# A change to a kernel

A Trainium2 kernel in Tile for eight cores. Each change is traced through the code before it is run; then its result is given, and at the end why.

## The inputs

From the reference program:

~~~python
D_MODEL = 1024
BATCH = 1
SEQ = 512
DEPTH = 2
N_MIXERS = 2
N_META = 16
N_S5_LAYERS = (DEPTH + N_MIXERS - 1) // N_MIXERS
N_ATTN_LAYERS = DEPTH // N_MIXERS
S5_GROUP = 16
S5_GROUPS = D_MODEL // S5_GROUP
S5_STATE = 64
DT_MIN = 1e-3
DT_MAX = 1e-1
DA_HEADS = 8
DA_HEAD_DIM = D_MODEL // DA_HEADS // 2
DA_V_DIM = 2 * DA_HEAD_DIM
ROPE_THETA = 10000.0
Q_BLOCK = 128
D_FF = 256 * ((int(8 * D_MODEL / 3) + 255) // 256)
CONV_WIDTH = 3
EPS = 1e-6
kernel_name = "hybrid_s5_diffattn_convffn"
~~~

The reference program's inputs, by name, type and shape, before any split over the cores:

~~~text
x: bfloat16 [1, 512, 1024]
meta_tokens: bfloat16 [16, 1024]
norm_mix_gain: bfloat16 [2, 1024]
norm_ffn_gain: bfloat16 [2, 1024]
s5_a_re: bfloat16 [1, 64, 64]
s5_a_im: bfloat16 [1, 64, 64]
s5_log_dt: bfloat16 [1, 64]
s5_b_re: bfloat16 [1, 64, 64, 16]
s5_b_im: bfloat16 [1, 64, 64, 16]
s5_c_re: bfloat16 [1, 64, 16, 64]
s5_c_im: bfloat16 [1, 64, 16, 64]
s5_d: bfloat16 [1, 1024]
s5_w_glu: bfloat16 [1, 1024, 2048]
s5_b_glu: bfloat16 [1, 2048]
attn_w_qkv: bfloat16 [1, 1024, 3072]
attn_lambda: bfloat16 [1, 4, 64]
attn_subln_gain: bfloat16 [1, 128]
attn_w_o: bfloat16 [1, 1024, 1024]
ffn_w_up: bfloat16 [2, 1024, 5632]
ffn_conv_w: bfloat16 [2, 3, 5632]
ffn_conv_b: bfloat16 [2, 5632]
ffn_w_down: bfloat16 [2, 2816, 1024]
final_norm_gain: bfloat16 [1024]
~~~

## The kernel

This version passes the check below. Parts that the changes do not touch are left out, as marked.

~~~python
import math
import numpy as np
import concourse.bass as bass
from concourse import mybir
BF = mybir.dt.bfloat16
F32 = mybir.dt.float32
ALU = mybir.AluOpType
ACT = mybir.ActivationFunctionType
AX = mybir.AxisListType
ALLC = ("core_a", "core_b", "hbm")
G8 = [list(range(8))]
L = 528
EPS = 1e-6
LAMBDA_INIT = 0.8 - 0.6 * math.exp(-0.3 * 1)
TAUS = list(range(8, -1, -1)) + list(range(1, 9))
NT = len(TAUS)
TWO_PI = 6.2831845
MAGIC = 12582912.0
JS = [(0, 128), (128, 128), (256, 96)]
CH0 = [(0, 272), (272, 256)]
CH1 = [(14, 258), (272, 256)]
KT = [(0, 68), (68, 68), (136, 68), (204, 68), (272, 128), (400, 128)]
NKT = [2, 3, 4, 5, 6]
QT = [(14, 86), (100, 86), (186, 86), (272, 128), (400, 128)]
# ... lines 25 to 42 left out
def _const_tables():
    p = np.arange(128)
    ident = np.eye(128, dtype=np.float32)
    perm = np.zeros((128, 128), np.float32)
# ... lines 47 to 62 left out
    ph = np.stack(
# ... lines 64 to 69 left out
        axis=1,
    )
    kk = np.tile(np.arange(66, dtype=np.float32)[None, :], (128, 1))
    f32c = np.concatenate([tau, ph, kk], axis=1).astype(np.float32)
    return bfc, f32c, rope.astype(np.float32)
def kernel(tc, ins, outs):
    import contextlib
    import ml_dtypes
    nc = tc.nc
    V, S, P, T, D = nc.vector, nc.scalar, nc.gpsimd, nc.tensor, nc.sync
    out = outs[0]
    bfc_np, f32c_np, rope_np = _const_tables()
    bfc_d = nc.inline_tensor(bfc_np.astype(ml_dtypes.bfloat16), name="bfc")
    f32c_d = nc.inline_tensor(f32c_np, name="f32c")
# ... lines 84 to 91 stand in the diff
        hall = pt([128, 8, L], BF, "hall")
        oall = zall
# ... lines 94 to 103 stand in the diff
        def bcast(dst, src, pattern="R p f -> S p R f"):
            r = next(sem_it)
            inc = cc.remote_dma_broadcast_einops(dst, src, remote_sem=r, repeat=pattern)
            cc.wait_inc(r, inc, acquire=[dst])
        s5es = contextlib.ExitStack()
        s5p = s5es.enter_context(tc.sbuf_pool(name="s5p", bufs=1))
        def st(shape, dt, name):
            return s5p.tile(shape, dt, name=name)
        S.preload_act_table_set("natural_log_exp_and_others")
        rr = st([8, 4, 128], BF, "rr")
        D.dma_start(out=rr[:, 0, 0:64], in_=ins["s5_a_re"][0])
        D.dma_start(out=rr[:, 1, 0:64], in_=ins["s5_a_im"][0])
        ldt = st([128, 8], BF, "ldt")
        D.dma_start(out=ldt[:], in_=ins["s5_log_dt"][0].partition_broadcast(128))
        bfc = pt([128, 576], BF, "bfcs")
        D.dma_start(out=bfc[:], in_=bfc_d[:, :])
        ident, swp, perm, mask = bfc[:, 0:128], bfc[:, 64:192], bfc[:, 192:320], bfc[:, 320:576]
        f32c = st([128, NT + 4 + 66], F32, "f32cs")
        D.dma_start(out=f32c[:], in_=f32c_d[:, :])
        dgn = st([8, 2, 16], BF, "dgn")
        D.dma_start(out=dgn[:, 0, :], in_=ins["s5_d"][0].rearrange("(g c) -> g c", g=8))
        D.dma_start(out=dgn[:, 1, :], in_=ins["norm_mix_gain"][0].rearrange("(g c) -> g c", g=8))
# ... lines 126 to 129 left out
        D.dma_start(out=xt[2:66], in_=ins["x"][0].rearrange("(k t) c -> k t c", t=8))
        D.dma_start(out=xt[0:2], in_=ins["meta_tokens"][:, :].rearrange("(k t) c -> k t c", t=8))
# ... lines 132 to 146 left out
        D.dma_start(out=rb[2:4, :], in_=ins["norm_ffn_gain"][:, :])
        D.dma_start(out=rb[4:5, :], in_=ins["norm_mix_gain"][1:2, :])
        D.dma_start(out=rb[5:6, :], in_=ins["attn_subln_gain"][:, :])
# ... lines 150 to 158 left out
        wup, wdn = [], []
# ... lines 160 to 179 left out
        wqkv = pt([128, 8, 3, 128], BF, "wqkv")
        wo = pt([128, 8, 128], BF, "wo")
        fgb = pt([128, 128], BF, "fgb")
# ... lines 183 to 200 left out
        vt = st([128, 8, 15, 16], BF, "vt")
        P.memset(vt[:, :, 8:15, :], 0.0)
        r1 = st([128, 2, 8, 67], BF, "r1")
# ... lines 204 to 208 left out
        def rpow(o, i):
            P.tensor_tensor(out=o, in0=i, in1=nhalf[0 : o.shape[0], 0 : o.shape[1]], op=ALU.pow)
        def outer(eng, o, coef, mat, n, ng):
            eng.tensor_mul(
                out=o,
                in0=coef.unsqueeze(3).to_broadcast([128, ng, n, 16]),
                in1=mat.unsqueeze(2).to_broadcast([128, ng, n, 16]),
            )
        V.tensor_copy(out=rr[:, 0:2, 64:128], in_=rr[:, 0:2, 0:64])
# ... lines 218 to 221 left out
        pra = ps.tile([128, 4, 8], BF, name="mm")
# ... lines 223 to 226 left out
        V.tensor_copy(out=pa[:], in_=pra[:])
        dt_ = st([128, 8], F32, "dt_")
        S.activation(out=dt_[:], in_=ldt[:], func=ACT.Exp)
        ld = st([128, 8], F32, "ld")
        V.tensor_mul(out=ld[:], in0=lr, in1=dt_[:])
        mag = st([128, 8, NT], F32, "mag")
        taub = tau.unsqueeze(1).to_broadcast([128, 8, NT])
        V.tensor_mul(out=mag[:], in0=ld[:].unsqueeze(2).to_broadcast([128, 8, NT]), in1=taub)
        S.activation(out=mag[:], in_=mag[:], func=ACT.Exp)
# ... lines 236 to 243 left out
        V.tensor_mul(out=ya[:], in0=y1[:].unsqueeze(2).to_broadcast([128, 8, NT]), in1=taub)
# ... lines 245 to 253 left out
        pw = st([128, 2, 8, NT], F32, "pw")
        S.activation(out=pw[:], in_=yt[:], func=ACT.Sin, scale=TWO_PI)
# ... lines 256 to 263 left out
        V.tensor_scalar(out=y8[:], in0=y1[:], scalar1=8.0, scalar2=None, op0=ALU.mult)
        den = st([128, 8], F32, "den")
        den2 = st([128, 8], F32, "den2")
        V.tensor_mul(out=den[:], in0=lr, in1=lr)
        frac(V, V, y8[:], y8r[:])
        V.tensor_mul(out=den2[:], in0=li, in1=li)
        V.tensor_add(out=den[:], in0=den[:], in1=den2[:])
        yk = st([128, 8, 66], F32, "yk")
        ykr = st([128, 8, 66], F32, "ykr")
# ... lines 273 to 277 left out
        V.reciprocal(out=den[:], in_=den[:])
        ee = st([128, 2, 8], F32, "ee")
        V.tensor_mul(out=ee[:], in0=pa[:, 0:2], in1=den[:].unsqueeze(1).to_broadcast([128, 2, 8]))
        pbd = ps.tile([128, 2, 8, 16], F32, name="mm")
        for h in range(2):
            T.matmul(
                out=pbd[h * 64 : h * 64 + 64].rearrange("p i g c -> p (i g c)"),
                lhsT=ident[0:64, 0:64],
# ... lines 286 to 289 left out
        bf = st([128, 2, 8, 16], F32, "bf")
        S.copy(out=bf[:], in_=pbd[:])
        V.tensor_mul(out=pw[:], in0=pw[:], in1=mag[:].unsqueeze(1).to_broadcast([128, 2, 8, NT]))
        dl = st([128, 2, 8, 8], F32, "dl")
        V.tensor_sub(out=dl[:], in0=pw[:, :, :, 0:8], in1=pw[:, :, :, 1:9])
        gt = st([128, 2, 2, 8, 8], F32, "gt")
        for i in range(2):
            V.tensor_mul(
                out=gt[:, i], in0=dl[:], in1=ee[:, i].unsqueeze(1).unsqueeze(3).to_broadcast([128, 2, 8, 8])
            )
        gg_ = st([128, 2, 8, 8], F32, "gg_")
# ... lines 301 to 321 stand in the diff
        ct = st([128, 2, 128], F32, "ct")
        for i in range(2):
            S.activation(out=ct[:, i], in_=pc[i][:], func=ACT.Copy, scale=ph[:, 3:4])
        crs, cis = (ct[:, i].rearrange("p (g c) -> p g c", g=8) for i in range(2))
        e0 = st([128, 8, 16], BF, "e0")
        S.copy(out=e0[0:64], in_=crs[0:64])
        S.copy(out=e0[64:128], in_=cis[64:128])
        xg = st([66, 8, 8, 16], BF, "xg")
        S.copy(out=xg[:].rearrange("k g t c -> k t g c"), in_=xt[:].rearrange("k t (g c) -> k t g c", g=8))
# ... lines 331 to 339 stand in the diff
            T.transpose(pw_[:, g], vt[:, g, 0:8, :].rearrange("p j c -> p (j c)"), ident)
        rot = st([128, 2, 8, 66], F32, "rot")
        S.activation(out=rot[:, 1], in_=yk[:], func=ACT.Sin, scale=ph[:, 2:3])
        S.activation(out=rot[:, 0], in_=yk[:], func=ACT.Sin, scale=TWO_PI / 2.0)
# ... lines 344 to 361 stand in the diff
            T.matmul(out=ptp[:, g], lhsT=ident, rhs=dgb[:, g], start=True, stop=False, skip_group_check=True)
            for t in range(8):
                T.matmul(
                    out=ptp[:, g, t * 16 : t * 16 + 16],
                    lhsT=vt[:, g, 7 - t : 15 - t, :].rearrange("p j c -> p (j c)"),
                    rhs=e0[:, g, :],
                    start=False,
                    stop=t == 7,
                    skip_group_check=True,
                )
        rhl = st([66, 2, 8, 16], BF, "rhl")
        rstb = rst[:].unsqueeze(2).to_broadcast([66, 8, 16])
        V.tensor_copy(out=rhl[:, 0], in_=rstb)
        V.tensor_sub(out=rhl[:, 1], in0=rstb, in1=rhl[:, 0])
        prs = ps.tile([128, 66], F32, name="mm")
        for i in range(2):
            T.matmul(
                out=prs[:], lhsT=rhl[:, i].rearrange("k t c -> k (t c)"), rhs=ident[0:66, 0:66],
                start=i == 0, stop=i == 1,
# ... lines 381 to 386 stand in the diff
        for c, n in enumerate([34, 32]):
            S.copy(out=dec[c][:], in_=m8.unsqueeze(2).to_broadcast([128, 8, n]))
            S.activation(out=dec[c][:, :, 0:1], in_=dec[c][:, :, 0:1], func=ACT.Copy, scale=0.0)
        for h in range(2):
            S.copy(out=toep[:, 4 * h : 4 * h + 4], in_=ptp[:, 4 * h : 4 * h + 4])
        S.preload_act_table_set("gelu_apprx_tanh_and_others")
        rs = [st([128, 8, 34], F32, "rs0"), st([128, 8, 32], F32, "rs1")]
        zt = [st([34, 8, 8, 16], BF, "zt0"), st([32, 8, 8, 16], BF, "zt1")]
        zT = [st([128, 272], BF, "zT0"), st([128, 256], BF, "zT1")]
# ... lines 396 to 402 stand in the diff
                    T.matmul(
                        out=pvv[i][:, g, 0:kn], lhsT=wt[:, g, 64 * i : 64 * i + 128], rhs=u_, start=True, stop=True
                    )
            return pvv
        def s5_scan(c, pvv):
            k0, kn = CK[c]
            u1 = s5p.tile([128, 8, 34], F32, name=f"u1{c}")
            u2 = s5p.tile([128, 8, 34], F32, name=f"u2{c}")
            V.tensor_mul(out=u1[:, :, 0:kn], in0=pvv[0][:, :, 0:kn], in1=rot[:, 0, :, k0 : k0 + kn])
            V.tensor_mul(out=u2[:, :, 0:kn], in0=pvv[1][:, :, 0:kn], in1=rot[:, 1, :, k0 : k0 + kn])
            uu = st([128, 8, kn], F32, f"uu{c}")
            V.tensor_add(out=uu[:], in0=u1[:, :, 0:kn], in1=u2[:, :, 0:kn])
# ... lines 415 to 418 left out
            V.tensor_tensor_scan(
# ... lines 420 to 423 left out
                op0=ALU.mult,
                op1=ALU.add,
            )
            for i in range(2):
                V.tensor_mul(
                    out=r1[:, i, :, k0 + 1 : k0 + 1 + kn], in0=rs[c][:], in1=rot[:, i, :, k0 : k0 + kn]
                )
        def s5_toep(c):
            k0, kn = CK[c]
            py = pb.tile([128, 8, 128], F32, name="big")
            for g in range(8):
                T.matmul(
                    out=py[0:kn, g], lhsT=U[:, g, k0 : k0 + kn], rhs=toep[:, g], start=g % 4 == 0, stop=False,
                    skip_group_check=True,
                )
# ... lines 439 to 455 stand in the diff
                    func=ACT.Gelu_apprx_tanh,
                )
        def s5_send(c):
            k0, kn = CK[c]
            pz = ps.tile([128, 8, 34], BF, name="mm")
            for t in range(8):
                T.transpose(pz[:, t, 0:kn], zt[c][:, t].rearrange("k g c -> k (g c)"), ident[0:kn, 0:kn])
            V.tensor_copy(out=zT[c][:].rearrange("p (k t) -> p t k", t=8), in_=pz[:, :, 0:kn])
            t0, n = CH0[c]
            bcast(zall[:, :, t0 : t0 + n], zT[c][:])
        prb = ps.tile([128, 7, 8], BF, name="mm")
        T.transpose(prb[:, 6, 0:6], rb[0:6, :], ident[0:6, 0:6])
        for j, (o, sz) in enumerate(JS):
            for v in range(2):
                T.transpose(prb[0:sz, j * 2 + v], rc[:, v, o : o + sz], ident[0:8, 0:8])
        pv = pt([128, 8], F32, "pv")
        cw = pt([128, 3, 2, 8], F32, "cw")
        S.copy(out=pv[:, 0:6], in_=prb[:, 6, 0:6])
        S.copy(out=cw[:, 0:2], in_=prb[:, 0:4].rearrange("p (j v) e -> p j v e", v=2))
        S.copy(out=cw[0:96, 2], in_=prb[0:96, 4:6])
        hb = pt([128, 1], F32, "hb")
        S.activation(out=hb[:], in_=pv[:, 1:2], func=ACT.Copy, scale=0.5)
        sg = pt([128, 1], F32, "sg")
        S.activation(out=sg[:], in_=pv[:, 5:6], func=ACT.Copy, scale=float(1.0 - LAMBDA_INIT))
        pvA = s5_in(0)
        psw = pb.tile([128, 2, 512], F32, name="big")
# ... lines 482 to 493 left out
        hg = pt([128, L], F32, "hg")
        ph0 = ps.tile([128, 8, 66], BF, name="mm")
        for t in range(8):
            T.transpose(ph0[:, t], xt[:, t, :], ident[0:66, 0:66])
        S.copy(out=h0[:].rearrange("p (k t) -> p t k", t=8), in_=ph0[:])
# ... lines 499 to 504 left out
        wk = es.enter_context(tc.sbuf_pool(name="wk", bufs=2, reuse_waits="tile"))
# ... lines 506 to 508 left out
        h3b = pt([128, L], BF, "h3b")
        def rstd_ln(o, i):
            S.activation(out=o, in_=i, func=ACT.Ln, bias=epst[0 : o.shape[0]])
            S.activation(out=o, in_=o, func=ACT.Exp, scale=-0.5)
        def resid(pd, hprev, hnew, gain_next, t0, n):
            hs = wk.tile([128, 272], BF, name="hs")
            V.scalar_tensor_tensor(
                out=hs[:, 0:n], in0=pd[:, 0:n], scalar=gain_next, in1=hg[:, t0 : t0 + n], op0=ALU.mult, op1=ALU.add
            )
            V.tensor_add(out=hnew[:, t0 : t0 + n], in0=pd[:, 0:n], in1=hprev[:, t0 : t0 + n])
            bcast(hall[:, :, t0 : t0 + n], hs[:, 0:n])
            sq = wk.tile([128, 272], BF, name="sq")
            S.activation(out=sq[:, 0:n], in_=hnew[:, t0 : t0 + n], func=ACT.Square)
            return sq
        def row_sum(idx, sq, t0, n):
            pr = ps.tile([1, 272], F32, name="mm")
            T.matmul(out=pr[:, 0:n], lhsT=onesc[:], rhs=sq[:, 0:n], start=True, stop=True)
            row = wk.tile([1, 272], BF, name="row")
            S.copy(out=row[:, 0:n], in_=pr[:, 0:n])
# ... lines 528 to 536 stand in the diff
            sz = n // nt
            pc_ = ps.tile([128, 4], F32, name="mm")
            for i in range(nt):
                a = t0 + i * sz
                T.matmul(
                    out=pc_[0:sz, i : i + 1], lhsT=rall[idx][:, a : a + sz], rhs=ones8[:, 0:1], start=True, stop=True
                )
            rc_ = wk.tile([128, 4], F32, name="rc_")
            V.tensor_scalar(out=rc_[0:sz, 0:nt], in0=pc_[0:sz, 0:nt], scalar1=EPS, scalar2=None, op0=ALU.add)
            rpow(rc_[0:sz, 0:nt], rc_[0:sz, 0:nt])
            return rc_
        def rstd_bc(rc_, n):
            nt = NTC[n]
            sz = n // nt
            rh = wk.tile([128, 2, 4], BF, name="rh")
            V.tensor_copy(out=rh[0:sz, 0, 0:nt], in_=rc_[0:sz, 0:nt])
            V.tensor_sub(out=rh[0:sz, 1, 0:nt], in0=rc_[0:sz, 0:nt], in1=rh[0:sz, 0, 0:nt])
            dgt = wk.tile([128, 2, 272], BF, name="dgt")
            pr = ps.tile([128, 272], F32, name="mm")
            for i in range(2):
                V.tensor_mul(
                    out=dgt[0:sz, i, 0:n].rearrange("p (a b) -> p a b", a=nt),
                    in0=ident[0:sz, 0:sz].unsqueeze(1).to_broadcast([sz, nt, sz]),
                    in1=rh[0:sz, i, 0:nt].unsqueeze(2).to_broadcast([sz, nt, sz]),
                )
                T.matmul(
                    out=pr[:, 0:n], lhsT=onesb[0:sz, :], rhs=dgt[0:sz, i, 0:n], start=i == 0, stop=i == 1
                )
            rb_ = wk.tile([128, 272], F32, name="rstd")
            S.copy(out=rb_[:, 0:n], in_=pr[:, 0:n])
# ... lines 567 to 573 stand in the diff
                        out=pgv[v][:, 0:n], lhsT=wglu[:, r, v], rhs=zall[:, r, t0 : t0 + n], start=r == 0, stop=r == 7
                    )
            return pgv
        def glu_post(c, pgv):
            t0, n = CH0[c]
            tg = wk.tile([128, 272], F32, name="tg")
            S.activation(out=tg[:, 0:n], in_=pgv[1][:, 0:n], func=ACT.Tanh, scale=0.5, bias=hb[:])
            V.tensor_scalar(out=tg[:, 0:n], in0=tg[:, 0:n], scalar1=0.5, scalar2=0.5, op0=ALU.mult, op1=ALU.add)
            V.scalar_tensor_tensor(
                out=tg[:, 0:n], in0=pgv[0][:, 0:n], scalar=pv[:, 0:1], in1=tg[:, 0:n], op0=ALU.add, op1=ALU.mult
            )
            return resid(tg, h0, h1, pv[:, 2:3], t0, n)
        upb = [wk.tile([sz, 2, 2 + L], F32, name=f"up{j}") for j, (_, sz) in enumerate(JS)]
        class Ffn:
            def __init__(self, l, hidx, chunks, outch):
                self.l, self.hidx, self.chunks, self.outch = l, hidx, chunks, outch
                self.pu, self.acc, self.rc, self.rb = {}, {}, {}, {}
# ... lines 591 to 594 left out
            def mm(self, c, j):
                t0, n = self.chunks[c]
                o, sz = JS[j]
                pu_ = pb.tile([128, 2, 512], F32, name="big")
                for v in range(2):
                    for r in range(8):
                        T.matmul(
                            out=pu_[0:sz, v, 0:n],
                            lhsT=wup[self.l][:, r, v, o : o + sz],
                            rhs=hall[:, r, t0 : t0 + n],
                            start=r == 0,
                            stop=r == 7,
                        )
                self.pu[c, j] = pu_
            def evac(self, c, j):
                t0, n = self.chunks[c]
                to, no = self.outch[c]
                sz = JS[j][1]
                u = upb[j]
                V.tensor_mul(
                    out=u[:, :, 2 + t0 : 2 + t0 + n],
                    in0=self.pu[c, j][0:sz, :, 0:n],
                    in1=self.rb[c][0:sz, 0:n].unsqueeze(1).to_broadcast([sz, 2, n]),
                )
                for v in range(2):
                    a = wk.tile([128, 272], F32, name=f"acc{v}")
                    self.acc[c, j, v] = a
                    S.activation(
                        out=a[0:sz, 0:no],
                        in_=u[:, v, 2 + to : 2 + to + no],
                        func=ACT.Identity,
# ... lines 626 to 631 stand in the diff
                u = upb[j]
                def tap(eng, v, t):
                    a = self.acc[c, j, v]
                    eng.scalar_tensor_tensor(
                        out=a[0:sz, 0:no], in0=u[:, v, t + to : t + to + no],
                        scalar=cw[0:sz, j, v, self.l * 3 + t : self.l * 3 + t + 1], in1=a[0:sz, 0:no],
                        op0=ALU.mult, op1=ALU.add,
                    )
                tap(V, 0, 1)
                tap(V, 0, 0)
# ... lines 642 to 648 stand in the diff
        def down_mm(c, js, pd):
            t0, n = CH0[c]
            for j in js:
                sz = JS[j][1]
                for r in range(8):
                    T.matmul(
                        out=pd[:, 0:n],
                        lhsT=wdn[0][0:sz, j, r],
                        rhs=aall[j][:, r, t0 : t0 + n],
                        start=j == 0 and r == 0,
                        stop=j == 2 and r == 7,
                    )
        V.tensor_scalar(out=hg[:], in0=h0[:], scalar1=pv[:, 2:3], scalar2=None, op0=ALU.mult)
        for j in range(3):
            P.memset(upb[j][:, :, 0:2], 0.0)
# ... lines 664 to 670 stand in the diff
        f0.mm(0, 0)
        f0.cols(0)
        rowB = row_sum(0, sqB, *CH0[1])
        S.preload_act_table_set("silu_and_others")
        V.tensor_copy(out=wdn[0][0:1, 0, 0, 0:1], in_=rowB[0:1, 0:1])
        load_dn(0)
# ... lines 677 to 686 stand in the diff
        f0.bc(1)
        f0.taps(0, 1)
        f0.mm(1, 1)
        f0.evac(1, 0)
        f0.taps(0, 2)
        f0.mm(1, 2)
        f0.evac(1, 1)
        f0.taps(1, 0)
        for t0, n in CH0:
            next_gain(h1, pv[:, 4:5], t0, n)
        pdA = ps.tile([128, 272], F32, name="mm")
        down_mm(0, (0, 1, 2), pdA)
        f0.evac(1, 2)
        f0.taps(1, 1)
        f0.taps(1, 2)
        sqA = resid(pdA, h1, h2, pv[:, 4:5], *CH0[0])
        pdB = ps.tile([128, 272], F32, name="mm")
# ... lines 704 to 709 left out
        V.tensor_mul(out=lp[:], in0=lamt[:, 0:4:2, :], in1=lamt[:, 1:4:2, :])
        ls = wk.tile([128, 2], F32, name="ls")
        V.tensor_reduce(out=ls[:], in_=lp[:], axis=AX.X, op=ALU.add)
        S.activation(out=ls[:], in_=ls[:], func=ACT.Exp)
        nlam = pt([128, 1], F32, "nlam")
        V.tensor_sub(out=nlam[:], in0=ls[:, 1:2], in1=ls[:, 0:1])
        V.tensor_scalar(out=nlam[:], in0=nlam[:], scalar1=float(-LAMBDA_INIT), scalar2=None, op0=ALU.add)
        qT = pt([128, L], BF, "qT")
        kTt = pt([128, L], BF, "kTt")
        vs = pt([128, 6, 128], BF, "vs")
        oT = pt([128, L], F32, "oT")
        qk = {}
        def qk_mm(ci):
            t0, n = CH0[ci]
            kts = range(4) if ci == 0 else range(4, 6)
            kn = KT[kts[0]][1]
            pr = ps.tile([128, 272], F32, name="mm")
            T.matmul(out=pr[:, 0:n], lhsT=ones8[:], rhs=rall[1][:, t0 : t0 + n], start=True, stop=True)
            rb_ = wk.tile([128, 272], F32, name="rstd")
            rstd_ln(rb_[:, 0:n], pr[:, 0:n])
            pc_ = ps.tile([128, 4], F32, name="mm")
            for i, kt in enumerate(kts):
                k0 = KT[kt][0]
                T.matmul(
                    out=pc_[0:kn, i : i + 1], lhsT=rall[1][:, k0 : k0 + kn], rhs=ones8[:, 0:1], start=True, stop=True
# ... lines 735 to 748 stand in the diff
            qbs = []
            for w in range(2):
                qb = wk.tile([128, 272], BF, name=f"qb{w}")
# ... lines 752 to 784 stand in the diff
            nk = q0 + qn
            one = nk <= 512
            psc = [pb.tile([128, 2, 512], F32, name="big") for _ in range(1 if one else 2)]
            svs = []
            for c in range(2):
                if one:
                    p_ = psc[0]
                    segs, sv = [(0, nk, c)], p_[0:qn, c : c + 1, 0:nk]
                else:
                    p_ = psc[c]
                    hk = nk // 2
                    segs, sv = [(0, hk, 0), (hk, nk - hk, 1)], p_[0:qn, 0:2, 0:hk]
                for s0, sn, b in segs:
                    dg0 = max(q0 if qt else 0, s0)
                    lastm = dg0 < s0 + sn
                    T.matmul(
                        out=p_[0:qn, b, 0:sn],
                        lhsT=qT[64 * c : 64 * c + 64, q0 : q0 + qn],
                        rhs=kTt[64 * c : 64 * c + 64, s0 : s0 + sn],
                        start=True,
                        stop=not lastm,
                    )
                    if lastm:
                        off = 128 + dg0 - q0
                        T.matmul(
                            out=p_[0:qn, b, dg0 - s0 : sn],
                            lhsT=ident[:, 0:qn],
                            rhs=mask[:, off : off + s0 + sn - dg0],
                            start=False,
                            stop=True,
                        )
                svs.append((sv, len(segs)))
            att[qt] = [svs]
        def softmax(qt):
            q0, qn = QT[qt]
            nk = q0 + qn
            svs = att[qt][0]
            rsum = wk.tile([128, 2], F32, name="rsum")
            nmax = wk.tile([128, 2], F32, name="nmax")
            pms = []
            for c in range(2):
                V.tensor_reduce(out=nmax[0:qn, c : c + 1], in_=svs[c][0], axis=AX.XY, op=ALU.max, negate=True)
            for c in range(2):
                pm = wk.tile([128, 528], BF, name=f"pm{c}")
                S.activation(
                    out=pm[0:qn, 0:nk].rearrange("p (a b) -> p a b", a=svs[c][1]), in_=svs[c][0], func=ACT.Exp,
                    bias=nmax[0:qn, c : c + 1], accum_out=rsum[0:qn, c : c + 1],
                )
                pms.append(pm)
            att[qt] += [pms, rsum]
        def diags(qt):
            q0, qn = QT[qt]
            rsum = att[qt][2]
            rinv = wk.tile([128, 2], F32, name="rinv")
            V.reciprocal(out=rinv[0:qn], in_=rsum[0:qn])
            dgs = wk.tile([128, 2, 128], BF, name="dgs")
            V.tensor_scalar(
                out=dgs[0:qn, 0, 0:qn], in0=ident[0:qn, 0:qn], scalar1=rinv[0:qn, 0:1], scalar2=None, op0=ALU.mult
            )
            V.tensor_scalar(
                out=dgs[0:qn, 1, 0:qn], in0=ident[0:qn, 0:qn], scalar1=rinv[0:qn, 1:2], scalar2=nlam[0:qn],
                op0=ALU.mult, op1=ALU.mult,
            )
            att[qt].append(dgs)
        def ptrans(qt):
            q0, qn = QT[qt]
            nk = q0 + qn
            _, pms, _, dgs = att[qt]
            ptt = pb.tile([128, 8, 128], F32, name="big")
            nkt = NKT[qt]
            ks = [(k0, min(kn, nk - k0)) for k0, kn in KT[:nkt]]
            for kt, (k0, kn) in enumerate(ks):
                for c in range(2):
                    T.matmul(
                        out=ptt[0:kn, kt, 0:qn],
                        lhsT=pms[c][0:qn, k0 : k0 + kn],
                        rhs=dgs[0:qn, c, 0:qn],
                        start=c == 0,
# ... lines 863 to 869 stand in the diff
            groups = {}
            for kt, (k0, kn) in enumerate(ks):
                groups.setdefault(kn, []).append(kt)
            for gi, (kn, kts) in enumerate(groups.items()):
                a, b = kts[0], kts[-1] + 1
                if gi == 0:
# ... lines 876 to 891 stand in the diff
            S.activation(out=sq[:, 0:n], in_=oT[:, t0 : t0 + n], func=ACT.Square)
            return sq
        def subln(ci, sq):
            t0, n = CH1[ci]
            pm_ = ps.tile([128, 272], F32, name="mm")
            T.matmul(out=pm_[:, 0:n], lhsT=onesv[:], rhs=sq[:, 0:n], start=True, stop=True)
            ro = wk.tile([128, 272], F32, name="rstd")
            rstd_ln(ro[:, 0:n], pm_[:, 0:n])
            on = wk.tile([128, 272], BF, name="on")
            V.scalar_tensor_tensor(
                out=on[:, 0:n], in0=oT[:, t0 : t0 + n], scalar=sg[:], in1=ro[:, 0:n], op0=ALU.mult, op1=ALU.mult
            )
            bcast(oall[:, :, t0 : t0 + n], on[:, 0:n])
        def wo_mm(ci):
            t0, n = CH1[ci]
            pw1 = ps.tile([128, 272], F32, name="mm")
            for r in range(8):
                T.matmul(out=pw1[:, 0:n], lhsT=wo[:, r], rhs=oall[:, r, t0 : t0 + n], start=r == 0, stop=r == 7)
            return pw1
        def wo_post(ci, pw1):
            t0, n = CH1[ci]
            sq = resid(pw1, h2, h3, pv[:, 3:4], t0, n)
            V.tensor_copy(out=h3b[:, t0 : t0 + n], in_=h3[:, t0 : t0 + n])
# ... lines 915 to 962 stand in the diff
        S.preload_act_table_set("silu_and_others")
        sqA = wo_post(0, pwA)
        row_sum(2, sqA, *CH1[0])
        OUTCH = [(16, 256), (272, 256)]
        f1 = Ffn(1, 2, CH1, OUTCH)
        pwB = wo_mm(1)
        f1.mm(0, 0)
        sqB = wo_post(1, pwB)
        f1.cols(0)
# ... lines 972 to 981 stand in the diff
        f1.bc(1)
        f1.taps(0, 1)
        f1.mm(1, 1)
        f1.evac(1, 0)
        f1.taps(0, 2)
# ... lines 987 to 1046 stand in the diff
~~~

## The check

Each version is built for the chip and then run in the instruction-level simulator with its race detector on. The run must end, and the outputs must be finite and agree with the reference within bounds. A version can fail by a data race, a semaphore race, a deadlock, NaN or inf, wrong values, a read of memory that it has not written, or a refusal by the build. The simulator fills memory that was never written with NaN and refuses most reads of bytes that still belong to an earlier tile. Tile gives a tile its slot at its first write; tiles of one tag take their slots in the order in which the code first writes them, while other ready work may be reordered; a deadlock over slots is found when the kernel is built. The race detector takes semaphore waits and drains, with what follows from them, as order. Queue order serves between TensorE's matmuls and transposes, except in the row-tile case below; on another engine it does not order a compute instruction's write after an earlier compute instruction's read, whatever the distance. It also counts as data races, when nothing orders them, two engines on one PSUM bank and 32-partition quadrant, reads included; two matmuls from different row tiles of one tiling mode into one bank and quadrant; and two Pool instructions in which different Q7 cores both read or both write the same 16 partitions, the cores being counted from each operand's start partition. A wait on an engine's compute instruction covers its earlier compute instructions. Most reads of SBUF or PSUM bytes last written under another tensor's name are refused, padding included.

## Change 1, to the kernel above

~~~diff
--- before.py
+++ after.py
@@ -84,8 +84,8 @@
     rope_d = nc.inline_tensor(rope_np, name="ropec")
     with contextlib.ExitStack() as es:
         per = es.enter_context(tc.sbuf_pool(name="per", bufs=1))
-        ps = es.enter_context(tc.psum_pool(name="ps", bufs=4))
-        pb = es.enter_context(tc.psum_pool(name="pb", bufs=2))
+        ps = es.enter_context(tc.psum_pool(name="ps", bufs=2))
+        pb = es.enter_context(tc.psum_pool(name="pb", bufs=3))
         def pt(shape, dt, name):
             return per.tile(shape, dt, name=name)
         zall = pt([128, 8, L], BF, "zall")
@@ -94,10 +94,10 @@
         aall = [pt([sz, 8, L], BF, f"aall{j}") for j, (_, sz) in enumerate(JS)]
         rall = [pt([8, L], BF, f"rall{i}") for i in range(3)]
         ssall = pt([66, 8, 8], F32, "ssall")
-        fall = [pt([128, 8, 2, 129], BF, f"fall{c}") for c in range(2)]
+        fall = [pt([128, 8, 129], BF, f"fall{c}") for c in range(4)]
         shared = [zall, hall, *aall, *rall, ssall, *fall]
         cc = es.enter_context(
-            tc.collective(replica_groups=G8, shared_outs=[t[:] for t in shared], sems=32)
+            tc.collective(replica_groups=G8, shared_outs=[t[:] for t in shared], sems=36)
         )
         es.enter_context(tc.manual_schedule())
         sem_it = iter(cc.sems)
@@ -301,21 +301,27 @@
         V.tensor_add(out=gg_[:, 1], in0=gt[:, 1, 0], in1=gt[:, 0, 1])
         V.tensor_sub(out=gg_[:, 0], in0=gt[:, 0, 0], in1=gt[:, 1, 1])
         V.tensor_copy(out=cst[:, :, 1, :], in_=cst[:, :, 0, :])
-        va = st([128, 8, 8, 16], F32, "va")
-        vb = st([128, 8, 8, 16], F32, "vb")
-        outer(P, vb[:, 0:4], gg_[:, 1, 0:4], bf[:, 1, 0:4], 8, 4)
-        V.tensor_scalar(out=ykr[:], in0=yk[:], scalar1=MAGIC, scalar2=MAGIC, op0=ALU.add, op1=ALU.subtract)
-        outer(V, va[:], gg_[:, 0], bf[:, 0], 8, 8)
-        outer(V, vb[:, 4:8], gg_[:, 1, 4:8], bf[:, 1, 4:8], 8, 4)
-        for h in range(2):
-            hs_ = slice(4 * h, 4 * h + 4)
-            V.tensor_add(out=vt[:, hs_, 0:8, :], in0=va[:, hs_], in1=vb[:, hs_])
         xsq = st([66, 128], F32, "xsq")
         ss = st([66, 8], F32, "ss")
         for t in range(8):
             S.activation(
                 out=xsq[:], in_=xt[:, t, :], func=ACT.Square, scale=1.0 / 32.0, accum_out=ss[:, t : t + 1]
             )
+        va = st([128, 8, 8, 16], F32, "va")
+        vb = st([128, 8, 8, 16], F32, "vb")
+        outer(P, vb[:, 0:4], gg_[:, 1, 0:4], bf[:, 1, 0:4], 8, 4)
+        V.tensor_scalar(out=ykr[:], in0=yk[:], scalar1=MAGIC, scalar2=MAGIC, op0=ALU.add, op1=ALU.subtract)
+        bcast(ssall[:], ss[:])
+        P.tensor_sub(out=yk[:], in0=yk[:], in1=ykr[:])
+        outer(V, va[:], gg_[:, 0], bf[:, 0], 8, 8)
+        outer(V, vb[:, 4:8], gg_[:, 1, 4:8], bf[:, 1, 4:8], 8, 4)
+        rst = st([66, 8], F32, "rst")
+        V.tensor_reduce(out=rst[:], in_=ssall[:].rearrange("p r t -> p t r"), axis=AX.X, op=ALU.add)
+        V.tensor_scalar(out=rst[:], in0=rst[:], scalar1=EPS, scalar2=None, op0=ALU.add)
+        rpow(rst[:], rst[:])
+        for h in range(2):
+            hs_ = slice(4 * h, 4 * h + 4)
+            V.tensor_add(out=vt[:, hs_, 0:8, :], in0=va[:, hs_], in1=vb[:, hs_])
         pc = [ps.tile([128, 128], BF, name="mm") for _ in range(2)]
         for i in range(2):
             T.transpose(pc[i][:], cst[:, i].rearrange("p h n -> p (h n)"), ident)
@@ -331,9 +337,10 @@
         et = st([128, 2, 8, 8, 16], BF, "et")
         ea = st([128, 8, 8, 16], F32, "ea")
         eb = st([128, 8, 8, 16], F32, "eb")
-        bcast(ssall[:], ss[:])
-        P.tensor_sub(out=yk[:], in0=yk[:], in1=ykr[:])
         outer(P, ea[:, 0:4], pw[:, 0, 0:4, 9:17], crs[:, 0:4], 8, 4)
+        pu = ps.tile([128, 8, 66], BF, name="mm")
+        for g in range(8):
+            T.transpose(pu[:, g], xg[:, g].rearrange("k t c -> k (t c)"), ident[0:66, 0:66])
         wt = st([128, 8, 192], BF, "wt")
         pw_ = ps.tile([128, 8, 128], BF, name="mm")
         for g in range(8):
@@ -344,18 +351,10 @@
         S.copy(out=wt[:, :, 0:128], in_=pw_[:])
         S.activation(out=rot[:, 0], in_=rot[:, 0], func=ACT.Square, scale=math.sqrt(2.0))
         S.activation(out=rot[:, 0], in_=rot[:, 0], func=ACT.Identity, scale=-1.0, bias=1.0)
-        pu = ps.tile([128, 8, 66], BF, name="mm")
-        for g in range(8):
-            T.transpose(pu[:, g], xg[:, g].rearrange("k t c -> k (t c)"), ident[0:66, 0:66])
+        outer(V, eb[:], pw[:, 1, :, 9:17], cis, 8, 8)
         xgt = st([128, 8, 66], F32, "xgt")
         V.tensor_mul(out=xgt[:], in0=pu[:], in1=gcol.unsqueeze(2).to_broadcast([128, 8, 66]))
-        rst = st([66, 8], F32, "rst")
-        V.tensor_reduce(out=rst[:], in_=ssall[:].rearrange("p r t -> p t r"), axis=AX.X, op=ALU.add)
-        V.tensor_scalar(out=rst[:], in0=rst[:], scalar1=EPS, scalar2=None, op0=ALU.add)
-        rpow(rst[:], rst[:])
         outer(P, ea[:, 4:8], pw[:, 0, 4:8, 9:17], crs[:, 4:8], 8, 4)
-        outer(V, eb[:], pw[:, 1, :, 9:17], cis, 8, 8)
-        V.tensor_copy(out=wt[:, :, 128:192], in_=pw_[:, :, 0:64])
         toep = st([128, 8, 128], BF, "toep")
         ptp = pb.tile([128, 8, 128], F32, name="big")
         for g in range(8):
@@ -381,6 +380,7 @@
             )
         U = st([128, 8, 66], BF, "U")
         V.tensor_mul(out=U[:], in0=xgt[:], in1=prs[:].unsqueeze(1).to_broadcast([128, 8, 66]))
+        V.tensor_copy(out=wt[:, :, 128:192], in_=pw_[:, :, 0:64])
         P.tensor_add(out=et[:, 0], in0=ea[:], in1=eb[:])
         m8 = mag[:, :, 0]
         dec = [st([128, 8, 34], F32, "dec0"), st([128, 8, 32], F32, "dec1")]
@@ -396,7 +396,8 @@
         CK = [(0, 34), (34, 32)]
         def s5_in(c):
             k0, kn = CK[c]
-            pvv = [ps.tile([128, 8, 34], F32, name="mm") for _ in range(2)]
+            pv2 = pb.tile([128, 2, 512], F32, name="big")
+            pvv = [pv2[:, i, 0:272].rearrange("p (g k) -> p g k", g=8) for i in range(2)]
             for g in range(8):
                 u_ = U[:, g, k0 : k0 + kn]
                 for i in range(2):
@@ -439,17 +440,17 @@
             return py
         def s5_out(c, py):
             k0, kn = CK[c]
+            for g in range(8):
+                for i in range(2):
+                    T.matmul(
+                        out=py[0:kn, g],
+                        lhsT=r1[:, i, g, k0 : k0 + kn],
+                        rhs=et[:, i, g].rearrange("p t c -> p (t c)"),
+                        start=False,
+                        stop=i == 1,
+                        skip_group_check=True,
+                    )
             for h in range(2):
-                for g in range(4 * h, 4 * h + 4):
-                    for i in range(2):
-                        T.matmul(
-                            out=py[0:kn, g],
-                            lhsT=r1[:, i, g, k0 : k0 + kn],
-                            rhs=et[:, i, g].rearrange("p t c -> p (t c)"),
-                            start=False,
-                            stop=i == 1,
-                            skip_group_check=True,
-                        )
                 S.activation(
                     out=zt[c][:, :, 4 * h : 4 * h + 4, :].rearrange("k t g c -> k g t c"),
                     in_=py[0:kn, 4 * h : 4 * h + 4].rearrange("k g (t c) -> k g t c", t=8),
@@ -528,9 +529,7 @@
             bcast(rall[idx][:, t0 : t0 + n], row[:, 0:n], "R p f -> S (R p) f")
             return row
         def next_gain(h, gain, t0, n):
-            V.tensor_scalar(
-                out=hg[:, t0 : t0 + n], in0=h[:, t0 : t0 + n], scalar1=gain, scalar2=None, op0=ALU.mult
-            )
+            S.activation(out=hg[:, t0 : t0 + n], in_=h[:, t0 : t0 + n], func=ACT.Copy, scale=gain)
         NTC = {272: 4, 258: 3, 256: 2}
         def rstd_cols(idx, t0, n):
             nt = NTC[n]
@@ -567,7 +566,8 @@
             return rb_
         def glu_mm(c):
             t0, n = CH0[c]
-            pgv = [ps.tile([128, 272], F32, name="mm") for _ in range(2)]
+            pg = pb.tile([128, 2, 512], F32, name="big")
+            pgv = [pg[:, v] for v in range(2)]
             for v in (1, 0):
                 for r in range(8):
                     T.matmul(
@@ -626,6 +626,12 @@
                         scale=cw[0:sz, j, v, self.l * 3 + 2 : self.l * 3 + 3],
                         bias=cw[0:sz, j, v, 6 + self.l : 7 + self.l],
                     )
+                b1 = wk.tile([128, 272], F32, name="acc2")
+                self.acc[c, j, 2] = b1
+                S.activation(
+                    out=b1[0:sz, 0:no], in_=u[:, 1, to : to + no], func=ACT.Copy,
+                    scale=cw[0:sz, j, 1, self.l * 3 : self.l * 3 + 1],
+                )
             def taps(self, c, j):
                 to, no = self.outch[c]
                 sz = JS[j][1]
@@ -642,7 +648,7 @@
                 tap(V, 1, 1)
                 g, a = self.acc[c, j, 0], self.acc[c, j, 1]
                 S.activation(out=g[0:sz, 0:no], in_=g[0:sz, 0:no], func=ACT.Silu)
-                tap(V, 1, 0)
+                P.tensor_add(out=a[0:sz, 0:no], in0=a[0:sz, 0:no], in1=self.acc[c, j, 2][0:sz, 0:no])
                 ac = wk.tile([128, 272], BF, name=f"ac{j}")
                 P.tensor_mul(out=ac[0:sz, 0:no], in0=g[0:sz, 0:no], in1=a[0:sz, 0:no])
                 bcast(aall[j][:, :, to : to + no], ac[0:sz, 0:no])
@@ -664,7 +670,6 @@
         gA = glu_mm(0)
         gB = glu_mm(1)
         sqA = glu_post(0, gA)
-        S.preload_act_table_set("gelu_apprx_tanh_and_others")
         row_sum(0, sqA, *CH0[0])
         sqB = glu_post(1, gB)
         f0 = Ffn(0, 0, CH0, CH0)
@@ -677,10 +682,10 @@
         load_attn()
         f0.mm(0, 1)
         f0.bc(0)
+        f0.mm(0, 2)
         f0.evac(0, 0)
-        f0.mm(0, 2)
+        f0.evac(0, 1)
         f0.cols(1)
-        f0.evac(0, 1)
         f0.taps(0, 0)
         f0.mm(1, 0)
         f0.evac(0, 2)
@@ -735,14 +740,13 @@
                 )
             rcol = wk.tile([128, 4], F32, name="rcol")
             rstd_ln(rcol[0:kn, 0 : len(kts)], pc_[0:kn, 0 : len(kts)])
-            pqs = []
+            pq2 = pb.tile([128, 2, 512], F32, name="big")
+            pqs = [pq2[:, w] for w in range(2)]
             for w in range(2):
-                pq = ps.tile([128, 272], F32, name="mm")
                 for r in range(8):
                     T.matmul(
-                        out=pq[:, 0:n], lhsT=wqkv[:, r, w], rhs=hall[:, r, t0 : t0 + n], start=r == 0, stop=r == 7
+                        out=pqs[w][:, 0:n], lhsT=wqkv[:, r, w], rhs=hall[:, r, t0 : t0 + n], start=r == 0, stop=r == 7
                     )
-                pqs.append(pq)
             csn = wk.tile([128, 2, 272], F32, name="csn")
             for i in range(2):
                 V.tensor_mul(out=csn[:, i, 0:n], in0=rope[:, i, t0 : t0 + n], in1=rb_[:, 0:n])
@@ -752,33 +756,38 @@
                 S.activation(out=qb[:, 0:n], in_=pqs[w][:, 0:n], func=ACT.Copy, scale=0.125 if w == 0 else 1.0)
                 qbs.append(qb)
             qk[ci] = (pqs, qbs, csn, rcol)
-        def v_mm(ci):
-            kts = range(4) if ci == 0 else range(4, 6)
+        def v_mm(ci, part):
+            kts = [range(0, 2), range(2, 4), range(4, 5), range(5, 6)][2 * ci + part]
             kn = KT[kts[0]][1]
-            rcol = qk[ci][3]
-            pvx = pb.tile([128, 4, 128], F32, name="big")
-            for i, kt in enumerate(kts):
+            if part == 0:
+                qk[ci] += (pb.tile([128, 4, 128], F32, name="big"),)
+            pvx = qk[ci][4]
+            for kt in kts:
                 k0 = KT[kt][0]
                 for r in range(8):
                     T.matmul(
-                        out=pvx[0:kn, i], lhsT=hall[:, r, k0 : k0 + kn], rhs=wqkv[:, r, 2], start=r == 0, stop=r == 7
+                        out=pvx[0:kn, kt - 4 * ci], lhsT=hall[:, r, k0 : k0 + kn], rhs=wqkv[:, r, 2], start=r == 0,
+                        stop=r == 7,
                     )
-            for i, kt in enumerate(kts):
+        def v_evac(ci):
+            rcol, pvx = qk[ci][3:5]
+            for kt in range(4) if ci == 0 else range(4, 6):
+                kn, i = KT[kt][1], kt - 4 * ci
                 S.activation(out=vs[0:kn, kt], in_=pvx[0:kn, i], func=ACT.Copy, scale=rcol[0:kn, i : i + 1])
-        def rope_(ci):
+        def rope_(ci, w):
             t0, n = CH0[ci]
-            pqs, qbs, csn, _ = qk[ci]
-            for w, dst in ((0, qT), (1, kTt)):
-                pp = ps.tile([128, 272], F32, name="mm")
-                T.matmul(out=pp[:, 0:n], lhsT=perm, rhs=qbs[w][:, 0:n], start=True, stop=True)
-                q1 = wk.tile([128, 272], F32, name="q1")
-                q2 = wk.tile([128, 272], F32, name="q2")
-                V.scalar_tensor_tensor(
-                    out=q1[:, 0:n], in0=pqs[w][:, 0:n], scalar=0.125 if w == 0 else 1.0, in1=csn[:, 0, 0:n],
-                    op0=ALU.mult, op1=ALU.mult,
-                )
-                V.tensor_mul(out=q2[:, 0:n], in0=pp[:, 0:n], in1=csn[:, 1, 0:n])
-                V.tensor_add(out=dst[:, t0 : t0 + n], in0=q1[:, 0:n], in1=q2[:, 0:n])
+            pqs, qbs, csn = qk[ci][0:3]
+            dst = (qT, kTt)[w]
+            pp = ps.tile([128, 272], F32, name="mm")
+            T.matmul(out=pp[:, 0:n], lhsT=perm, rhs=qbs[w][:, 0:n], start=True, stop=True)
+            q1 = wk.tile([128, 272], F32, name="q1")
+            q2 = wk.tile([128, 272], F32, name="q2")
+            V.scalar_tensor_tensor(
+                out=q1[:, 0:n], in0=pqs[w][:, 0:n], scalar=0.125 if w == 0 else 1.0, in1=csn[:, 0, 0:n],
+                op0=ALU.mult, op1=ALU.mult,
+            )
+            V.tensor_mul(out=q2[:, 0:n], in0=pp[:, 0:n], in1=csn[:, 1, 0:n])
+            V.tensor_add(out=dst[:, t0 : t0 + n], in0=q1[:, 0:n], in1=q2[:, 0:n])
         att = {}
         def scores(qt):
             q0, qn = QT[qt]
@@ -863,7 +872,7 @@
                         stop=c == 1,
                     )
             att[qt] += [ptt, ks]
-        def pvmul(qt):
+        def pevac(qt):
             q0, qn = QT[qt]
             ptt, ks = att[qt][4:6]
             pts = wk.tile([128, 6, 128], BF, name="pts")
@@ -876,16 +885,20 @@
                     V.tensor_copy(out=pts[0:kn, a:b, 0:qn], in_=ptt[0:kn, a:b, 0:qn])
                 else:
                     S.copy(out=pts[0:kn, a:b, 0:qn], in_=ptt[0:kn, a:b, 0:qn])
+            att[qt].append(pts)
+        def pvmul(qt):
+            q0, qn = QT[qt]
+            ks, pts = att[qt][5:7]
             po = ps.tile([128, 128], F32, name="mm")
             for kt, (k0, kn) in enumerate(ks):
                 T.matmul(
                     out=po[:, 0:qn], lhsT=vs[0:kn, kt], rhs=pts[0:kn, kt, 0:qn], start=kt == 0,
                     stop=kt == len(ks) - 1,
                 )
-            return po
-        def oevac(qt, po):
+            att[qt].append(po)
+        def oevac(qt):
             q0, qn = QT[qt]
-            V.tensor_copy(out=oT[:, q0 : q0 + qn], in_=po[:, 0:qn])
+            V.tensor_copy(out=oT[:, q0 : q0 + qn], in_=att[qt][7][:, 0:qn])
         def subln_sq(ci):
             t0, n = CH1[ci]
             sq = wk.tile([128, 272], BF, name="sq")
@@ -915,48 +928,42 @@
             return sq
         qk_mm(0)
         rowB = row_sum(1, sqB, *CH0[1])
-        v_mm(0)
-        rope_(0)
+        v_mm(0, 0)
+        rope_(0, 0)
+        rope_(0, 1)
+        v_mm(0, 1)
         scores(0)
+        scores(1)
+        v_evac(0)
         softmax(0)
         qk_mm(1)
-        v_mm(1)
-        scores(1)
+        v_mm(1, 0)
+        softmax(1)
         diags(0)
-        softmax(1)
-        ptrans(0)
-        rope_(1)
+        rope_(1, 0)
+        rope_(1, 1)
         V.tensor_copy(out=wup[1][0:1, 0, 0, 0:1], in_=kTt[0:1, L - 1 : L])
         load_up(1)
         load_dn(1)
+        v_mm(1, 1)
+        v_evac(1)
         for t0, n in CH0:
             next_gain(h2, pv[:, 3:4], t0, n)
-        po = pvmul(0)
-        diags(1)
-        scores(2)
-        ptrans(1)
-        softmax(2)
-        oevac(0, po)
-        po = pvmul(1)
-        diags(2)
-        scores(3)
-        ptrans(2)
-        softmax(3)
-        oevac(1, po)
-        po = pvmul(2)
-        oevac(2, po)
-        sqA = subln_sq(0)
-        diags(3)
-        ptrans(3)
-        subln(0, sqA)
-        scores(4)
-        po = pvmul(3)
-        softmax(4)
-        oevac(3, po)
-        diags(4)
-        ptrans(4)
-        po = pvmul(4)
-        oevac(4, po)
+        for i in range(5):
+            if i + 2 < 5:
+                scores(i + 2)
+            ptrans(i)
+            if i + 1 < 5:
+                diags(i + 1)
+            pevac(i)
+            if i + 2 < 5:
+                softmax(i + 2)
+            if i == 3:
+                subln(0, sqA)
+            pvmul(i)
+            oevac(i)
+            if i == 2:
+                sqA = subln_sq(0)
         sqB = subln_sq(1)
         pwA = wo_mm(0)
         subln(1, sqB)
@@ -972,10 +979,10 @@
         row_sum(2, sqB, *CH1[1])
         f1.mm(0, 1)
         f1.bc(0)
+        f1.mm(0, 2)
         f1.evac(0, 0)
-        f1.mm(0, 2)
+        f1.evac(0, 1)
         f1.cols(1)
-        f1.evac(0, 1)
         f1.taps(0, 0)
         f1.mm(1, 0)
         f1.evac(0, 2)
@@ -987,60 +994,51 @@
         f1.mm(1, 2)
         f1.evac(1, 1)
         f1.taps(1, 0)
-        def fin_mm(ci, js, pfs):
-            to = OUTCH[ci][0]
+        def fin_mm(tt, js, pf):
             if 0 in js:
-                for i in range(2):
-                    tt = to + i * 128
-                    T.matmul(
-                        out=pfs[i][:], lhsT=h3b[:, tt : tt + 128], rhs=ident, start=True, stop=False
-                    )
+                T.matmul(out=pf, lhsT=h3b[:, tt : tt + 128], rhs=ident, start=True, stop=False)
             for j in js:
                 sz = JS[j][1]
-                for i in range(2):
-                    tt = to + i * 128
-                    for r in range(8):
-                        T.matmul(
-                            out=pfs[i][:],
-                            lhsT=aall[j][:, r, tt : tt + 128],
-                            rhs=wdn[1][0:sz, j, r],
-                            start=False,
-                            stop=j == 2 and r == 7,
-                        )
-        def fin_send(ci, pfs):
-            pay = wk.tile([128, 2, 129], BF, name="pay")
-            ssq = wk.tile([128, 2], F32, name="ssq")
-            for i in range(2):
-                junk = wk.tile([128, 128], F32, name="junk")
-                S.activation(out=junk[:], in_=pfs[i][:], func=ACT.Square, accum_out=ssq[:, i : i + 1])
-                V.tensor_mul(out=pay[:, i, 0:128], in0=pfs[i][:], in1=fgb[:])
-            S.copy(out=pay[:, :, 128], in_=ssq[:])
-            bcast(fall[ci][:].rearrange("p r i f -> p r (i f)"), pay[:].rearrange("p i f -> p (i f)"))
-        def fin_out(ci):
-            rt = wk.tile([128, 2], F32, name="rt")
-            V.tensor_reduce(
-                out=rt[:], in_=fall[ci][:, :, :, 128].rearrange("p r i -> p i r"), axis=AX.X, op=ALU.add
-            )
-            V.tensor_scalar(
-                out=rt[:], in0=rt[:], scalar1=1.0 / 1024.0, scalar2=EPS, op0=ALU.mult, op1=ALU.add
-            )
+                for r in range(8):
+                    T.matmul(
+                        out=pf,
+                        lhsT=aall[j][:, r, tt : tt + 128],
+                        rhs=wdn[1][0:sz, j, r],
+                        start=False,
+                        stop=j == 2 and r == 7,
+                    )
+        def fin_send(k, pf):
+            pay = wk.tile([128, 129], BF, name="pay")
+            ssq = wk.tile([128, 1], F32, name="ssq")
+            junk = wk.tile([128, 128], F32, name="junk")
+            S.activation(out=junk[:], in_=pf, func=ACT.Square, accum_out=ssq[:])
+            V.tensor_mul(out=pay[:, 0:128], in0=pf, in1=fgb[:])
+            S.copy(out=pay[:, 128:129], in_=ssq[:])
+            bcast(fall[k][:], pay[:])
+        def fin_out(k):
+            rt = wk.tile([128, 1], F32, name="rt")
+            V.tensor_reduce(out=rt[:], in_=fall[k][:, :, 128], axis=AX.X, op=ALU.add)
+            V.tensor_scalar(out=rt[:], in0=rt[:], scalar1=1.0 / 1024.0, scalar2=EPS, op0=ALU.mult, op1=ALU.add)
             rpow(rt[:], rt[:])
-            of = wk.tile([128, 2, 8, 128], BF, name="of")
-            for i in range(2):
-                V.tensor_scalar(
-                    out=of[:, i], in0=fall[ci][:, :, i, 0:128], scalar1=rt[:, i : i + 1], scalar2=None, op0=ALU.mult
-                )
-                row = OUTCH[ci][0] - 16 + i * 128
-                (D if i == 0 else S).dma_start(
-                    out=out[0, row : row + 128, :].rearrange("p (r c) -> p r c", r=8), in_=of[:, i]
-                )
-        pfs = [[ps.tile([128, 128], F32, name="mm") for _ in range(2)] for _ in range(2)]
-        fin_mm(0, (0, 1, 2), pfs[0])
+            of = wk.tile([128, 8, 128], BF, name="of")
+            V.tensor_scalar(out=of[:], in0=fall[k][:, :, 0:128], scalar1=rt[:], scalar2=None, op0=ALU.mult)
+            D.dma_start(out=out[0, k * 128 : k * 128 + 128, :].rearrange("p (r c) -> p r c", r=8), in_=of[:])
+        pfs = []
+        for ci in range(2):
+            pf2 = pb.tile([128, 2, 512], F32, name="big")
+            pfs += [pf2[:, i, 0:128] for i in range(2)]
+        for k in range(2):
+            fin_mm(16 + k * 128, (0, 1, 2), pfs[k])
         f1.evac(1, 2)
         f1.taps(1, 1)
         f1.taps(1, 2)
         fin_send(0, pfs[0])
-        fin_mm(1, (0, 1, 2), pfs[1])
         fin_send(1, pfs[1])
+        for k in (2, 3):
+            fin_mm(16 + k * 128, (0, 1), pfs[k])
         fin_out(0)
-        fin_out(1)
+        for k in (2, 3):
+            fin_mm(16 + k * 128, (2,), pfs[k])
+            fin_send(k, pfs[k])
+        for k in (1, 2, 3):
+            fin_out(k)
~~~

### Trace

1. Hunks in order.
- Pools: `ps` 4→2, `pb` 2→3. `fall` becomes four [128,8,129]; `sems` 32→36.
- S5 setup: squares, `bcast(ssall)`, `yk` subtract and `rst` chain move up. `pu` moves before `pw_`, `eb` before `xgt`, and the last `wt` copy after `U`.
- `s5_in`, `glu_mm` and the q/k products take one two-bank `big` tile each.
- `s5_out` splits matmuls from activations.
- `next_gain` moves to ScalarE.
- A gelu preload is dropped.
- `evac` gains `acc2`; Pool adds it in `taps`.
- Both FFNs reorder `mm(0,2)`, `evac(0,1)`, `cols(1)`.
- `v_mm`, `rope_` and `pvmul` are split, and attention becomes a loop.
- The tail works per 128 rows.

2. Banks. A `big` tile [128,2,512] F32 is 4096 B, two banks. 2 + 3·2 = 8, the whole PSUM; formerly 4 + 2·2 = 8. It fits.

3. Semaphores. Users of `bcast`: ssall 1, zall 2, hall 6, rall 6, aall 12, oall 2, fall 4, giving 33. The old count was 31 of 32; 33 of 36 does not exhaust the iterator.

4. Do two `mm` slots suffice in setup? Printed order: pra, pbd, pc0, pc1, pu, pw_, prs, prb.
- pu needs pc0, released by the ScalarE `ct[:, 0]`; pw_ needs pc1, released by `ct[:, 1]`. Both come before any wait on pu, and `xg` follows them on ScalarE.
- prs needs pu, released by `xgt` on VectorE. `xgt` waits only on the pu transposes and on `eb`, whose `cis` comes from `ct`.
- prb needs prs, released by `U`; pw_ is released only after it, by `S.copy(out=wt[:, :, 0:128]...)` and the moved copy after `U`. `U` waits on prs, issued before prb.

No cycle. `wt[:, :, 128:192]` is written before `pvA = s5_in(0)` reads 64:192.

5. Moved `rst` chain. `ss` is filled by eight ScalarE squares ahead of `bcast(ssall[:], ss[:])`. VectorE reduces `ssall` after the second `outer`, and Pool runs `rpow(rst[:], rst[:])` after `yk`. Pool waits on VectorE's `tensor_scalar`; VectorE next does the `vt` adds, needing `vb[:, 0:4]`, which Pool issued earlier. Nothing waits backwards. `rhl` reads `rst` later. Every core sends before it waits, so the exchange cannot lock.

6. `s5_in`: `pv2[:, i, 0:272]` viewed as 8×34 holds i in separate banks. Could `start=True` for each g hurt a neighbour? The Trainium skill's PSUM page says it clears bits over the bank, not data, and each g is one finished matmul. Values stay. In `s5_out` each half of `py` is one bank; the accumulations for g 0..7 still follow `s5_toep`'s start at g%4==0, and both activations come after them. The order of `s5_in(1)` and the `s5_toep` calls is left out.

7. `glu_mm`: v is a bank, columns 0:n with n at most 272. gA, gB and `f0.mm(0, 0)` fill three slots; `mm(0,1)` needs gA, read by `glu_post(0)` earlier. The dropped preload sits between Tanh and the silu preload, with only Square, Copy and Identity printed in between; the tables page says cheap functions are in every set. `next_gain` uses Copy with a [128,1] scale, the form `ct` already uses; the `hg` write waits on earlier reads by Tile's tracking, and both `pdA` and `pdB` residuals follow it.

8. `acc2`. The removed `tap(V, 1, 0)` added u[:,1, to:to+no]·cw[..., l*3]. The new Copy computes that product and Pool adds it, so the sum matches.
- Are its columns written? to=0 reads 0:2 from the Pool memset; to=272 reads 272,273, written by chunk 0 (up to 273); for f1, to=16 reads from 16 = 2+14. Written each time.
- Pool operands are SBUF F32 starting at partition 0, so each core touches its own partitions, and the following multiply is ordered by Tile.
- acc slots (two): evac00, evac01, taps00, evac02, taps01, evac10, taps02, evac11, taps10, evac12. At most two are open before a taps closes one.
- u buffers: evac(1,j) writes from column 274, clear of chunk 0's reads.
- `big` for the FFN: mm00, mm01, mm02 occupy three; mm10 waits on evac00, mm11 on evac01, mm12 on evac02, all earlier.

9. Attention `big` slots, by hand (a, b, c):
- pq2(0)=a, pvx0=b, scores0=c, scores1=a after both `rope_(0, …)`.
- pq2(1)=b after `v_evac(0)`, pvx1=c after `softmax(0)`.
- i=0: scores2=a after `softmax(1)`; ptt0=b after `rope_(1, 1)`.
- i=1: scores3=c after `v_evac(1)`; ptt1=b after `pevac(0)`.
- i=2: scores4 has nk=528, two tiles: a after `softmax(2)`, b after `pevac(1)`. ptt2=c after `softmax(3)`.
- i=3: ptt3=c after `pevac(2)`. i=4: ptt4=a after `softmax(4)`.

Every release is written in an earlier line, so no engine waits on its own later work.

10. Lists. `att[qt]`: svs 0, pms 1, rsum 2, dgs 3; `ptrans` unpacks four, right for i=0 (`diags(0)` printed before) and later (`diags(i + 1)`). ptt 4, ks 5, pts 6, po 7 match `[4:6]`, `[5:7]`, `[7]`. `qk[ci]` grows to five at part 0; `[3:5]` is rcol, pvx. `v_mm` indices: ci=1 gives kt-4 = 0,1, as `v_evac` reads.

`wk` tags: pm of softmax(2) reuses pm of 0 after `ptrans(0)`; dgs of 2 reuses dgs 0; rsum of 3 follows `diags(1)`. All precede. `subln(0, sqA)` at i=3 uses sqA from i=2, when oT 14..272 is complete.

11. Cross-core reuse of `hall`: could a peer overwrite chunk 0 while `v_mm(0, 1)` reads it? A peer's h3 chunk 0 needs this core's oall chunk 0, which needs `pvmul(2)` over kt 0..3, hence all of v chunk 0. That closes it. Chunk 1 closes likewise through `pvmul(4)`; f0's reads close through aall, since `pdA` needs j=2.

12. `mm` in attention and after: pr, pc_, pp, po, pm_, pwA, pwB are each read shortly after; pwA and pm_ are the most that overlap before `wo_post(0)`. pdA frees in `resid` before another tile is needed, as far as printed.

13. Tail. pfs k uses bank k%2 of its own tile; k=0,1 take mm10's slot after `evac(1, 0)`, k=2,3 mm11's after `evac(1, 1)`. For k=2,3, js (0,1) starts each bank with the h3b matmul, then (2) finishes; the other k is in another bank, so its start clears nothing here. tt=16,144 lie in chunk 0, 272,400 in chunk 1. Output row k*128 matches tt-16. ScalarE and VectorE both read `pf`; the Tile tracker serialises same-bank pairs. `pay` is wholly written (0:128 and 128). Its third use waits for the first send to release it. Each `fin_out(k)` follows every core's `fin_send(k)`. `rt` [128,1] suits `rpow`.

SBUF: `of` falls by 4096 B over two slots, acc2 adds 2176 B; the total shrinks.

14. Weighing: no fault was found. The riskiest access is scores(4) taking two `big` slots at i=2; `softmax(2)` and `pevac(1)` close it. Left-out lines around psw and `s5_toep` carry the remaining doubt, as a slot deadlock. The forecast is a pass.

Verdict before the run: it passes the check (chance of passing: 86 in 100).

### Result

The version passed the check.

## Why change 1 passed

A near version was refused by the build:

~~~text
ValueError: I-768: Engine Pool is invalid for TensorScalarPtr instruction. Must be DVE. A scalar_tensor_tensor runs only on the Vector engine (DVE), and the compiler refuses the program. Use nc.vector.scalar_tensor_tensor
~~~

From that version to this one:

~~~diff
--- before.py
+++ after.py
@@ -98,5 +98,5 @@
         shared = [zall, hall, *aall, *rall, ssall, *fall]
         cc = es.enter_context(
-            tc.collective(replica_groups=G8, shared_outs=[t[:] for t in shared], sems=32)
+            tc.collective(replica_groups=G8, shared_outs=[t[:] for t in shared], sems=36)
         )
         es.enter_context(tc.manual_schedule())
@@ -627,4 +627,10 @@
                         bias=cw[0:sz, j, v, 6 + self.l : 7 + self.l],
                     )
+                b1 = wk.tile([128, 272], F32, name="acc2")
+                self.acc[c, j, 2] = b1
+                S.activation(
+                    out=b1[0:sz, 0:no], in_=u[:, 1, to : to + no], func=ACT.Copy,
+                    scale=cw[0:sz, j, 1, self.l * 3 : self.l * 3 + 1],
+                )
             def taps(self, c, j):
                 to, no = self.outch[c]
@@ -643,5 +649,5 @@
                 g, a = self.acc[c, j, 0], self.acc[c, j, 1]
                 S.activation(out=g[0:sz, 0:no], in_=g[0:sz, 0:no], func=ACT.Silu)
-                tap(P, 1, 0)
+                P.tensor_add(out=a[0:sz, 0:no], in0=a[0:sz, 0:no], in1=self.acc[c, j, 2][0:sz, 0:no])
                 ac = wk.tile([128, 272], BF, name=f"ac{j}")
                 P.tensor_mul(out=ac[0:sz, 0:no], in0=g[0:sz, 0:no], in1=a[0:sz, 0:no])
~~~

The change most easily breaks in `taps`, where part of a multiply-add leaves Vector for Pool. The near version wrote `tap(P, 1, 0)`, so Pool received `scalar_tensor_tensor`, and the build stopped: "Engine Pool is invalid for TensorScalarPtr instruction. Must be DVE". That rule comes from the message.

This version splits the operation. In `evac`, ScalarE forms `u[:, 1, to : to + no]` times `cw[0:sz, j, 1, self.l * 3 : self.l * 3 + 1]` into `acc2`; Pool then runs only `P.tensor_add`. The sum is that of the old `tap(V, 1, 0)`. All operands of the add are SBUF F32 tiles starting at partition 0, so each Q7 core touches only its own partitions, in this add and in the `P.tensor_mul` behind it.

The other difference is `sems=36`. Each `bcast` takes one semaphore through `next(sem_it)`: 1 for `ssall`, 2 for `zall`, 6 for `hall`, 6 for `rall`, 12 for `aall`, 2 for `oall` and 4 for `fall`, which is 33. With the near version's 32 the iterator would likely run out at the last broadcast (not run, since the Pool refusal came first). With `fall` in two pieces the count was 31, so 32 sufficed.

On a chip. No chip run of this version is shown, and a pass in the simulator leaves that open.

The trace in hindsight. The forecast was right. Step 8 checked the product and Pool's operands, not that Pool accepts the instruction; step 3's count of 33 against 36 holds on recount. The final weighing chose the score slots as riskiest, while the near run points at Pool.

Step 7 is false: "with only Square, Copy and Identity printed in between". `glu_post(1, gB)`, with its `ACT.Tanh`, also follows the dropped preload; before the silu preload Identity is not printed.

Step 4 is false: "`xgt` waits only on the pu transposes and on `eb`". `xgt` also reads `gcol`, whose definition is left out.

The result settles the doubt about a slot deadlock around `psw` and `s5_toep`, where steps 6 and 14 met left-out lines.

To carry over. When a Vector operation moves to Pool, check that Pool accepts that instruction, not only its operands: `scalar_tensor_tensor` is refused there. When one broadcast becomes several, recount the semaphores drawn.
